# A change to a kernel

A Trainium2 kernel in raw Bass. Each change is traced through the code before it is run; then its result is given, and at the end why.

## The inputs

From the reference program:

~~~python
D_MODEL = 1024
BATCH = 1
SEQ = 256
DEPTH = 2
CTX_LEN = 256
GRID_W = 64
N_EVEN = (DEPTH + 1) // 2
N_ODD = DEPTH // 2
EPS = 1e-6
NEG_INF = -1e30
ATT_HEADS = 8
ATT_KV_HEADS = 2
ATT_GROUP = ATT_HEADS // ATT_KV_HEADS
ATT_HEAD_DIM = 64
WINDOW = 128
ATT_BLOCK = 128
ROPE_BASE = 10000.0
DN_HEADS = 8
DN_HEAD_DIM = 64
DN_WIDTH = DN_HEADS * DN_HEAD_DIM
DN_CONV = 5
DN_CHUNK = 64
HYB_SPLITS = (ATT_HEADS * ATT_HEAD_DIM, ATT_KV_HEADS * ATT_HEAD_DIM, ATT_KV_HEADS * ATT_HEAD_DIM,
              3 * DN_WIDTH, DN_WIDTH, 2 * DN_HEADS, 2 * DN_HEADS)
HYB_IN = sum(HYB_SPLITS)
HYB_MIX = ATT_HEADS * ATT_HEAD_DIM + DN_WIDTH
SSM_D_INNER = 2 * D_MODEL
SSM_HEAD_DIM = 64
SSM_HEADS = SSM_D_INNER // SSM_HEAD_DIM
SSM_GROUPS = 4
SSM_STATE = 128
SSM_CONV = 5
SSM_CHUNK = 128
SSM_CONV_DIM = SSM_D_INNER + 2 * SSM_GROUPS * SSM_STATE
SSM_SPLITS = (SSM_D_INNER, SSM_CONV_DIM, 2 * SSM_HEADS)
SSM_IN = sum(SSM_SPLITS)
FFN_DIM = 2816
FFN_CONV = 3
f32 = jnp.float32
~~~

The reference program's inputs, by name, type and shape:

~~~text
x: float32 [1, 256, 1024]
c: float32 [1, 1024]
ctx: float32 [1, 256, 1024]
c_ctx: float32 [1024]
mod_w: float32 [2, 1024, 6144]
mod_b: float32 [2, 6144]
norm_mix_g: float32 [2, 1024]
norm_ffn_g: float32 [2, 1024]
ffn_up: float32 [2, 1024, 5632]
ffn_conv: float32 [2, 3, 5632]
ffn_down: float32 [2, 2816, 1024]
hyb_w_in: float32 [1, 1024, 2848]
hyb_w_out: float32 [1, 1024, 1024]
att_sink: float32 [1, 8]
dn_conv: float32 [1, 5, 1536]
dn_a_log: float32 [1, 2, 8]
dn_dt_bias: float32 [1, 2, 8]
dn_norm_g: float32 [1, 64]
ssm_w_in: float32 [1, 1024, 5184]
ssm_conv: float32 [1, 5, 3072]
ssm_a_log: float32 [1, 2, 32]
ssm_dt_bias: float32 [1, 2, 32]
ssm_d: float32 [1, 32]
ssm_norm_g: float32 [1, 2048]
ssm_w_out: float32 [1, 2048, 1024]
final_g: float32 [1024]
~~~

## The kernel

This version passes the check below. Parts that the changes do not touch are left out, as marked.

~~~python
from contextlib import ExitStack
import numpy as np
import concourse.bass as bass
from concourse import mybir
ALU = mybir.AluOpType
ACT = mybir.ActivationFunctionType
AXX = mybir.AxisListType.X
F32 = mybir.dt.float32
F32R = mybir.dt.float32r
P = 128
D = 1024
KD = D // P
LC = 256
LL = 256
T = LC + LL
GRID_W = 64
EPS = 1e-6
NEG = -1e30
AH, AKV, HD = 8, 2, 64
# ... lines 20 to 22 left out
DNC = 64
# ... lines 24 to 29 left out
SH = SI // 64
# ... lines 31 to 46 left out
COL = {}
# ... lines 48 to 53 left out
def constants():
# ... lines 55 to 67 left out
    up = np.where(p[None, :] > p[:, None], NEG, 0.0)
# ... lines 69 to 85 left out
    step = np.ones((P, T))
    step[:, ::SC] = 0.0
    last, first = np.zeros((P, P)), np.zeros((P, P))
# ... lines 89 to 94 left out
class Tally:
    def __init__(self, sem):
        self.sem, self.base = sem, 0
    def at(self, n):
        return self.base + n
    def end(self, n):
        self.base += n
    def take(self, n):
        self.base += n
        return Mark(self.sem, self.base - n)
class Mark:
    def __init__(self, sem, base):
        self.sem, self.base = sem, base
    def at(self, n):
        return self.base + n
def take(tallies, counts):
    return tuple(t.take(n) for t, n in zip(tallies, counts))
class Chain:
    def __init__(self, sem):
        self.sem, self.n = sem, 0
    def link(self, eng, ins):
        self.n += 1
        ins.then_inc(self.sem, 1)
        eng.wait_ge(self.sem, self.n)
# ... lines 119 to 121 left out
        self.plan, self.need, self.total, self.issued = [], [], [0, 0], 0
        self.kinds = {"split": 0, "mod": 0, "extra": 0}
    def add(self, kind, parts):
        g = len(self.plan)
        self.plan.append((kind, self.kinds[kind], parts))
        self.kinds[kind] += 1
        self.total[g % 2] += 16 * len(parts)
        self.need.append(self.total[g % 2])
        return g
class Core:
    pass
def hyb_loads(k, w):
    r = w.rearrange("(k p) n -> p k n", p=P)
    s = k.stream
    first = None
    for a in range(2):
        parts = [((par * P, P), r[:, :, (4 * par + 2 * a) * HD:(4 * par + 2 * a) * HD + P]) for par in range(2)]
        g = s.add("split", parts)
        first = g if first is None else first
# ... lines 141 to 144 left out
            s.add("split", [((0, 2 * P), r[:, :, c0 + 2 * P * h:c0 + 2 * P * h + 2 * P])])
    return first
def col_loads(k, w, c0, c1, width=2 * P):
    r = w.rearrange("(k p) n -> p k n", p=P)
# ... lines 149 to 155 stand in the diff
        if c < len(first):
            slots.append(first[c])
# ... lines 158 to 168 stand in the diff
    slots = []
    for s in range(n_slots):
        ahead = [k.stream.add("extra", parts) for parts in extra] if s == n_slots - 1 else None
        slots.append(k.stream.add("split", [("rows", None, r[s])]))
    return slots, ahead
def att_row_loads(k, w, extra):
    slots = []
    for half in (1, 0):
        parts = []
        for par in range(2):
            rows = w[4 * par * HD:(4 * par + 4) * HD, half * 512:half * 512 + 512]
            parts.append(("rows4", par, rows.rearrange("(k p) n -> p k n", p=HD)))
# ... lines 181 to 183 left out
    ahead = [k.stream.add("extra", parts) for parts in extra]
# ... lines 185 to 192 left out
def issue_loads(k, sp, upto):
    s = k.stream
    upto = min(upto, len(s.plan))
    while s.issued < upto:
        g = s.issued
        kind, n, parts = s.plan[g]
        if g >= 2:
# ... lines 200 to 206 left out
            else:
                sp.wait_ge(k.mod_used.sem, m + 1)
        for part in parts:
            if part[0] in ("rows", "rows4"):
                dst = s.raw[:, g % 2, :].rearrange("p (k n) -> p k n", k=4 if part[0] == "rows4" else 2)
                if part[1] is not None:
                    dst = dst[part[1] * HD:part[1] * HD + HD]
                src = part[2]
            else:
                (c0, w), src = part
                dst = s.raw[:, g % 2, :].rearrange("p (k n) -> p k n", k=KD)[:, :, c0:c0 + w]
            sp.dma_start(dst, src).then_inc(s.landed[g % 2], 16)
        s.issued += 1
def await_load(k, eng, g):
    eng.wait_ge(k.stream.landed[g % 2], k.stream.need[g])
def split_hi(k, act, g, width=None):
# ... lines 223 to 227 left out
    act.activation(hi, raw, ACT.Copy).then_inc(k.hi_done.sem, 1)
# ... lines 229 to 237 left out
        ins = act.activation(split_heads(k.whi, n, h, j), raw_heads(k, g, h, j), ACT.Copy)
# ... lines 239 to 245 left out
        ins = dve.tensor_tensor(split_heads(k.wlo, n, h, j), raw_heads(k, g, h, j), split_heads(k.whi, n, h, j).bitcast(F32), ALU.subtract)
# ... lines 247 to 261 left out
    ins = act.activation(k.whi[:, n % 2, w], k.stream.raw[:, g % 2, w], ACT.Copy)
# ... lines 263 to 270 left out
    ins = dve.tensor_tensor(k.wlo[:, n % 2, w], k.stream.raw[:, g % 2, w], k.whi[:, n % 2, w].bitcast(F32), ALU.subtract)
# ... lines 272 to 279 left out
    ins = dve.tensor_tensor(k.wlo[:, n % 2, w], k.stream.raw[:, g % 2, w], k.whi[:, n % 2, w].bitcast(F32), ALU.subtract)
    if h == 1:
        ins.then_inc(k.lo_done.sem, 1)
def extra_hi(k, act, g):
    await_load(k, act, g)
    act.activation(k.xhi[:, k.stream.plan[g][1] % 2, :], k.stream.raw[:, g % 2, :], ACT.Copy).then_inc(k.x_hi_done.sem, 1)
def extra_lo(k, dve, g):
    await_load(k, dve, g)
    e = k.stream.plan[g][1]
    dve.wait_ge(k.x_hi_done.sem, k.x_hi_done.at(e + 1))
    dve.tensor_tensor(k.xlo[:, e % 2, :], k.stream.raw[:, g % 2, :], k.xhi[:, e % 2, :].bitcast(F32), ALU.subtract).then_inc(k.x_lo_done.sem, 1)
def view(k, slot, width):
    if width is None:
# ... lines 293 to 298 stand in the diff
    return k.mod_early_last[half][:, :, :] if g == 3 else k.mod_early[g][:, 4 * half:4 * half + 4, :]
def mod_products(k, pe, m):
    g, half = divmod(m, 2)
    n = mod_batch(g)
    i, last = MOD_BATCHES[n].index(g), len(MOD_BATCHES[n]) - 1
    if g < len(k.mod_early):
        pe.wait_ge(k.mod_in[g], 32)
        w = early_half(k, g, half)
    else:
        load = k.mod_load[m]
        await_load(k, pe, load)
        w = k.stream.raw[:, load % 2, :].rearrange("p (k n) -> p k n", k=4)
    if half == 0 and i == 0 and n > 0:
        pe.wait_ge(k.mod_out, n)
    c = 14 - 2 * i
    for j in range(4):
# ... lines 315 to 320 stand in the diff
def mod_turn(k, pe, n):
    pe.wait_ge(k.mod_rowed, n + 1)
    w = 2 * len(MOD_BATCHES[n])
    for j in range(4):
        mm = pe.matmul(k.pb[7][:, w * j:w * j + w], k.modrow[:, j * P:j * P + P], k.pick[:, 0:w], start=True, stop=True)
    mm.then_inc(k.mod_turned, 1)
def mod_bias(k, dve, n):
# ... lines 328 to 338 stand in the diff
        c = COL["norm_mix_g"] + 4 * r
        gb = k.par[:, c:c + 4].rearrange("p (m s) -> p m s", s=1).to_broadcast([P, 4, 2])
        k.vchain.link(dve, dve.scalar_tensor_tensor(out=k.gain[:, 0, 0, 4 * r:4 * r + 4, :], in0=k.mod[:, 0, 8 + 4 * r:12 + 4 * r, :],
                                                    scalar=1.0, in1=gb, op0=ALU.add, op1=ALU.mult))
        return
    for which, at in enumerate((2, 8)):
        if i <= at < i + ng:
# ... lines 346 to 348 left out
            k.vchain.link(dve, dve.scalar_tensor_tensor(out=k.gain[:, layer, which, :, :], in0=k.mod[:, layer, 4 * at:4 * at + KD, :],
                                                        scalar=1.0, in1=gb, op0=ALU.add, op1=ALU.mult))
def stage_start(k, a, hT, lT, first, xtok, rows, crow, sq, r, xnorm):
    nc = k.nc
    with ExitStack() as st:
# ... lines 354 to 381 left out
        def load_mod(eng, g):
            for half in range(2):
                r = a["mod_w"][0].rearrange("(h k p) n -> h p k n", k=4, p=P)[half]
                eng.dma_start(early_half(k, g, half), r[:, :, g * 512:g * 512 + 512]).then_inc(k.mod_in[g], 16)
# ... lines 386 to 395 left out
        def _(pool):
            pool.memset(k.condpad[:, :, :], 0.0).then_inc(k.s_set, 1)
            pool.memset(k.ones[:, :], 1.0).then_inc(k.s_set, 1)
# ... lines 399 to 404 left out
        def _(act):
# ... lines 406 to 409 left out
            for t, parts in enumerate(ROWS):
                at = 0
                for name, cnt in parts:
# ... lines 413 to 415 left out
                    elif name == "dn_norm_g":
                        for half in range(2):
                            act.dma_start(rows[at:at + 1, t, half * HD:half * HD + HD], a["dn_norm_g"]).then_inc(k.s_rows, 16)
# ... lines 419 to 433 left out
            act.activation(k.condpad[:, :, 14:16].rearrange("p k s -> p s k"),
                           k.pb[6][:, 0:16].rearrange("p (s k) -> p s k", s=2), ACT.Silu).then_inc(k.s_cond, 1)
# ... lines 436 to 443 left out
            act.activation(r[:, :], k.pb[6][:, 0:P], ACT.Sqrt, bias=k.eps[:, 0:1], scale=1.0 / D).then_inc(root_done.sem, 1)
            act.wait_ge(k.s_rows, 16 * k.n_rows)
            act.activation(k.dncol[32:48, 2:3], k.dncol[32:48, 0:1], ACT.Exp).then_inc(k.s_exp, 1)
            act.activation(k.smcol[0:2 * SH, 2:3], k.smcol[0:2 * SH, 0:1], ACT.Exp).then_inc(k.s_exp, 1)
            mod_row(k, act, 0)
            query_hi(k, act, first, 0, k.x_hi_done.sem)
            def high(c):
                act.wait_ge(hl_done.sem, hl_done.at(c + 1))
                act.wait_ge(h_done.sem, h_done.at(c + 1))
                act.activation(hT[:, c, :], h(c), ACT.Copy).then_inc(hi_done.sem, 1)
            act.wait_ge(hl_done.sem, hl_done.at(1))
            for c in range(KD):
# ... lines 456 to 462 left out
                act.activation(h(c)[:, 0:LC], xn(c)[:, 0:LC], ACT.Identity, bias=k.mod[:, 0, c, 0:1],
                               scale=k.gain[:, 0, 0, c, 0:1]).then_inc(h_done.sem, 1)
# ... lines 465 to 470 left out
        def _(pe):
# ... lines 472 to 490 left out
            pe.wait_ge(k.s_cond, 1)
# ... lines 492 to 502 left out
            pe.matmul(head_bank[:, 0:AH + SH], k.ones[0:1, :], k.sinkrow[0:1, :], start=True, stop=True).then_inc(k.s_turn.sem, 1)
# ... lines 504 to 530 left out
        def _(dve):
# ... lines 532 to 551 left out
            for c in range(KD):
                if c == 4:
                    low(3)
                    dve.wait_ge(k.hi_done.sem, k.stream.plan[first][1] + 1)
                    query_lo(k, dve, first, 1, k.lo_done.sem)
                    normed(4)
                    dve.wait_ge(k.s_exp, 2)
# ... lines 559 to 572 left out
            dve.wait_ge(k.hi_done.sem, k.stream.plan[first + 1][1] + 1)
# ... lines 574 to 585 left out
        mm = pe.matmul(out, wh, xh, start=(start and n == 0), stop=False)
# ... lines 587 to 589 left out
        mm = pe.matmul(out, wl, xh, start=False, stop=(stop and n == last))
    return mm
def conv_taps(k, dve, acc, bank, w, taps, n_seg):
    half = taps // 2
# ... lines 594 to 600 left out
        ins = dve.scalar_tensor_tensor(out=ao, in0=bo, scalar=w(j), in1=ao, op0=ALU.mult, op1=ALU.add)
# ... lines 602 to 608 left out
        mm = pe.matmul(out[par * HD:par * HD + HD, :], bc(one, [n, HD]), rows, start=True, stop=True)
# ... lines 610 to 612 left out
def stage_hyb_attention(k, a, d, g0, hT, lT, qkvT, zT, gt, attq, cath, catl):
# ... lines 614 to 616 left out
    with ExitStack() as st:
        def sb(name, shape, dt=F32):
            return st.enter_context(nc.sbuf_tensor(name, shape, dt))
# ... lines 620 to 632 left out
        step = rt[:, :, :].rearrange("p a n -> p (a n)")[0:16, :]
# ... lines 634 to 654 left out
        NP = 16
# ... lines 656 to 674 left out
        def _(pe):
            def gemm(i, half):
# ... lines 677 to 686 left out
                mm = split_matmuls(pe, k.pb[i % 2][0:w, :], [
                    (wh[:, kk, m * P:m * P + w], wl[:, kk, m * P:m * P + w], hT[:, kk, :], lT[:, kk, :]) for kk in range(4 * half, 4 * half + 4)],
                    start=(half == 0), stop=(half == 1), frees=k.w_used.sem if half == 0 and m == 0 and s > 0 else None)
# ... lines 690 to 806 left out
        def _(act):
# ... lines 808 to 811 left out
            def gates():
# ... lines 813 to 885 left out
        def _(dve):
# ... lines 887 to 916 left out
            def gates(i):
# ... lines 918 to 1018 left out
class RowGemm:
    def __init__(self, k, layer, gate, g, n_slots, pairs_of, t0, up=None, opens=False, ynorm=None, parts=1):
# ... lines 1021 to 1024 left out
        self.up, self.opens, self.ynorm = up, opens, ynorm
# ... lines 1026 to 1031 left out
    def pe(self, pe, after=None, first=0):
        k, n = self.k, self.n
        for s in range(first, self.n_slots):
# ... lines 1035 to 1037 left out
            if self.up is not None:
                pe.wait_ge(self.up.gl_done.sem, self.up.gl_done.at(2 * s + 2))
# ... lines 1040 to 1047 left out
            if s == 0 and self.ynorm is not None:
                early, late = (0, 1, 2, 4, 5, 6), (3, 7)
# ... lines 1050 to 1057 left out
            elif s < self.n_slots - 1:
                for q in range(2):
                    for m in (0, 1, 2, 3, 6, 7, 4, 5) if s == 0 and self.up is not None and self.up.paired else range(KD):
                        if s == 0 and q == 0 and m >= 4 and self.up is not None:
                            i = next(i for i in range(2 * KF - 4, 2 * KF) if self.up.bank_at(i) == ROW_BANKS[m])
                            pe.wait_ge(self.up.conv_done.sem, self.up.conv_done.at(i + 1))
                        if s == 0 and q == 0 and m == 3 and self.up is not None and self.up.mods is not None:
                            pe.wait_ge(k.mod_out, mod_batch(self.up.mods // 2) + 1)
# ... lines 1066 to 1103 left out
class OutProduct(RowGemm):
# ... lines 1105 to 1117 left out
    def pe_rest(self, pe, out, after):
        k = self.k
        ctx, lat = slice(0, LC), slice(LC, T)
# ... lines 1121 to 1141 left out
        self.delta(pe, 2, ctx, frees=k.w_used.sem)
# ... lines 1143 to 1145 left out
        self.pe(pe, after, first=3)
class Squares:
    def __init__(self, k, row, sq, acc, sq_done, acc_done):
        self.k, self.row, self.sq, self.acc, self.sq_done, self.acc_done = k, row, sq, acc, sq_done, acc_done
# ... lines 1150 to 1155 left out
    def dve_add(self, dve, j):
# ... lines 1157 to 1159 left out
        first = self.sq[:, 0, :] if j == 1 else self.acc[:, :]
        dve.tensor_tensor(self.acc[:, :], first, self.sq[:, j % 2, :], ALU.add).then_inc(self.acc_done.sem, 1)
# ... lines 1162 to 1166 left out
class Norm:
# ... lines 1168 to 1185 left out
    def act_root(self, act):
        k, rows = self.k, 32 * self.nt
        act.wait_ge(self.sum_done.sem, self.sum_done.at(1))
        act.activation(self.r[0:rows, :], self.sum_bank[0:rows, 0:P], ACT.Sqrt, bias=k.eps[0:rows, 0:1],
                       scale=1.0 / D).then_inc(self.root_done.sem, 1)
# ... lines 1191 to 1263 left out
class PartNorm:
# ... lines 1265 to 1276 left out
    def part(self, x, p, c):
# ... lines 1278 to 1280 left out
    def acc(self, p):
# ... lines 1282 to 1286 left out
    def act_carry(self, act, m):
        row = self.row
        act.wait_ge(row.out_done.sem, row.out_done.at(m + 1))
        act.activation(self.tmp(m), row.bank(m)[:, row.cols(1)], ACT.Copy,
                       scale=self.k.mod[:, row.layer, row.gate * KD + m, self.seg(1):self.seg(1) + 1]).then_inc(self.tmp_done.sem, 1)
# ... lines 1292 to 1304 left out
    def pool_add(self, pool, p, j):
# ... lines 1306 to 1308 left out
        first = self.sq(KD * p) if j == 1 else self.acc(p)
        pool.tensor_tensor(self.acc(p), first, self.sq(KD * p + j), ALU.add).then_inc(self.acc_done.sem, 1)
# ... lines 1311 to 1324 left out
    def act_root(self, act, p):
        k, rows = self.k, 32 * self.nt
        act.wait_ge(self.sum_done.sem, self.sum_done.at(p + 1))
        act.activation(self.b.pr[0:rows, p, :], k.pb[ROW_BANKS[0]][0:rows, 0:P], ACT.Sqrt, bias=k.eps[0:rows, 0:1],
                       scale=1.0 / D).then_inc(self.root_done.sem, 1)
# ... lines 1330 to 1352 left out
    def act_hi(self, act, n):
# ... lines 1354 to 1356 left out
        act.activation(self.part(self.hT, p, c), self.xn(n), ACT.Identity,
                       bias=k.mod[:, self.layer, 3 * self.which * KD + c, s:s + 1]).then_inc(self.hi_done.sem, 1)
    def dve_lo(self, dve, n):
# ... lines 1360 to 1362 left out
        dve.scalar_tensor_tensor(out=self.part(self.lT, p, c), in0=self.xn(n), scalar=k.mod[:, self.layer, 3 * self.which * KD + c, s:s + 1],
                                 in1=self.part(self.hT, p, c).bitcast(F32), op0=ALU.add, op1=ALU.subtract).then_inc(self.lo_done.sem, 1)
# ... lines 1365 to 1409 left out
    def pool(self, pool):
        for j in range(1, 6):
            self.pool_add(pool, 0, j)
        for m in range(KD):
            self.pool_carry(pool, m)
        for j in range(1, 6):
            self.pool_add(pool, 1, j)
# ... lines 1417 to 1432 left out
class FfnUp:
    def __init__(self, k, layer, slots, after, norm, gh, gl, acc, mods=None, paired=False):
        self.mods, self.paired = mods, paired
        self.slots = slots + [after]
        self.k, self.layer, self.norm, self.gh, self.gl, self.acc = k, layer, norm, gh, gl, acc
# ... lines 1438 to 1449 left out
        at = COL["ffn_conv"] + self.layer * 6 * KF + (i // 2) + (i % 2) * KF
        return lambda j: self.k.par[:, at + 2 * KF * j:at + 2 * KF * j + 1]
    def pe(self, pe):
# ... lines 1453 to 1457 left out
        for s in range(2 if self.paired else 1, KF):
            ns = k.stream.plan[self.slots[s]][1]
# ... lines 1460 to 1463 left out
            for m in range(2):
                i = 2 * s + m
                if self.before(i) >= 0:
                    pe.wait_ge(self.conv_done.sem, self.conv_done.at(self.before(i) + 1))
# ... lines 1468 to 1477 stand in the diff
            a = acc[:, (2 * s + 1) % 4, :]
            act.wait_ge(self.conv_done.sem, self.conv_done.at(2 * s + 2))
            act.activation(a, a, ACT.Silu).then_inc(self.silu_done.sem, 1)
        def hi(s):
            act.wait_ge(self.prod_done.sem, self.prod_done.at(s + 1))
            act.activation(self.gh(s), acc[:, (2 * s) % 4, :], ACT.Copy).then_inc(self.gh_done.sem, 1)
        for s in range(KF):
            for n in ((2, 3), (), ())[s] if self.paired and s < 3 else (s + 1,) if s > 0 else ():
# ... lines 1486 to 1491 stand in the diff
            for m in range(2):
# ... lines 1493 to 1503 stand in the diff
            a, b = acc[:, (2 * s) % 4, :], acc[:, (2 * s + 1) % 4, :]
            dve.wait_ge(self.silu_done.sem, self.silu_done.at(s + 1))
            dve.tensor_tensor(a, a, b, ALU.mult).then_inc(self.prod_done.sem, 1)
        def lo(s):
            dve.wait_ge(self.gh_done.sem, self.gh_done.at(s + 1))
            dve.tensor_tensor(self.gl(s), acc[:, (2 * s) % 4, :], self.gh(s).bitcast(F32), ALU.subtract).then_inc(self.gl_done.sem, 1)
        for s in range(KF):
# ... lines 1511 to 1516 left out
            for m in range(2):
                i = 2 * s + m
                dve.wait_ge(self.seed_done.sem, self.seed_done.at(i + 1))
                conv_taps(k, dve, acc[:, i % 4, :], self.bank(i), self.taps(i), 3, self.n // LC).then_inc(self.conv_done.sem, 1)
# ... lines 1521 to 1525 left out
class Final:
# ... lines 1527 to 1554 left out
    def act(self, act):
        k = self.k
        act.activation(k.scratch[0:1, 0:1], k.eps[0:1, 0:1], ACT.Sqrt)
        for m in range(KD):
            self.squares.act_square(act, m)
            g = k.par[:, COL["final_g"] + m:COL["final_g"] + m + 1]
            act.activation(self.xs[:, m, :], k.xT[:, m, LC:T], ACT.Copy, scale=g).then_inc(self.g_done.sem, 1)
# ... lines 1562 to 1567 left out
        for h in range(2):
            act.activation(self.xg[:, 1, h * 512:h * 512 + 512], self.turn_banks[1][h][:, :], ACT.Copy,
                           scale=self.ss[:, 1:2]).then_inc(self.y1_done.sem, 1)
# ... lines 1571 to 1601 left out
def delta_columns(k, st, gt):
    d = Deltas()
    def sb(name, shape):
        return st.enter_context(k.nc.sbuf_tensor(name, shape, F32, side="right"))
# ... lines 1606 to 1614 left out
def delta_buffers(k, d, st):
    nc = k.nc
    def sb(name, shape, dt=F32):
        return st.enter_context(nc.sbuf_tensor(name, shape, dt))
# ... lines 1619 to 1628 left out
def stage_delta_solve(k, d, qkvT, zT, of, ob, hi, lo, row, upto):
# ... lines 1630 to 1634 left out
    LV = 5
    NP = NCH // 2
# ... lines 1637 to 1641 left out
    mods = {it: [] for it in range(NP * LV)}
# ... lines 1643 to 1645 left out
    with ExitStack() as st:
        def sb(name, shape):
            return st.enter_context(nc.sbuf_tensor(name, shape, F32))
        dec = sb("decay", [P, 8, DNC])
        AT, Tm, Om, Xm = d.AT, d.Tm, d.Om, d.Xm
        S = sb("dn_state", [P, 2, 8, DNC])
# ... lines 1652 to 1667 left out
        def at(j):
            return AT[:, j % 4, :, :]
# ... lines 1670 to 1698 left out
        def _(pe):
# ... lines 1700 to 1846 left out
            for n, (name, s) in enumerate(tail):
# ... lines 1848 to 1852 left out
                for m, c in blocks[2 * n - 2:2 * n]:
                    if c == 0 and m < 7:
                        pe.wait_ge(fl_done.sem, fl_done.at(m - 3))
                    elif c == 0:
                        pe.wait_ge(k.lo_done.sem, k.stream.plan[row.g[0]][1] + 1)
                    row.att(pe, m, c)
        @block.scalar
        def _(act):
# ... lines 1861 to 1867 left out
            def keys(j):
                act.wait_ge(kv_done.sem, kv_done.at(j + 1))
                act.activation(d.kvtok[:, ORDER[j], 0, :, :], v8(kv_bank(j)[:, :])[:, 0:4, :], ACT.Copy).then_inc(kc_done.sem, 1)
            def turned(j):
                act.wait_ge(t2_done.sem, t2_done.at(j + 1))
                act.activation(Tm[:, j % 4, :, :], v8(spread_bank(j)[:, :]), ACT.Copy).then_inc(t2c_done.sem, 1)
# ... lines 1874 to 1886 left out
            for pi in range(NP):
                for lv in range(LV):
                    it = pi * LV + lv
                    for l in range(2):
                        e = event(pi, lv, l)
                        act.wait_ge(x_done.sem, x_done.at(e + 1))
                        act.activation(Xm[:, l, :, :], v8(XY(l)[:, :]), ACT.Copy).then_inc(xc_done.sem, 1)
# ... lines 1894 to 1913 left out
                    else:
                        if lv == 0:
                            act.activation(zT[:, :, :], zT[:, :, :], ACT.Silu).then_inc(zs_done.sem, 1)
# ... lines 1917 to 1929 left out
        def _(pool):
# ... lines 1931 to 1937 left out
            def queries(j):
                n = ORDER[j]
                gt = v24(d.grow[:, :, n * DNC:n * DNC + DNC])
# ... lines 1941 to 2110 left out
class DeltaOut:
# ... lines 2112 to 2114 left out
        self.of, self.ob, self.z, self.hi, self.lo = (x[:, :, w] for x in (of, ob, zT, hi, lo))
# ... lines 2116 to 2149 left out
    def dve_scale(self, dve, half):
        k = self.k
        ng = k.par[:, COL["dn_norm_g"]:COL["dn_norm_g"] + 1]
# ... lines 2153 to 2168 left out
class SsmIn:
# ... lines 2170 to 2182 left out
        self.gates = SsdGates(k, b, self)
# ... lines 2184 to 2273 left out
    def act(self, act):
        k, b, chunks, acc = self.k, self.b, self.chunks, self.b.acc
        def seed(i, j):
# ... lines 2277 to 2280 left out
            act.activation(acc[:, j % 4, 0:n], self.bank(i)[:, 0:n], ACT.Copy, scale=self.taps(j)(2)).then_inc(self.seed_done.sem, 1)
        def silu(i, j):
# ... lines 2283 to 2286 left out
            act.activation(self.feature(j), acc[:, j % 4, 0:n], ACT.Silu).then_inc(self.silu_done.sem, 1)
        def tok(j):
            act.wait_ge(self.tr_done.sem, self.tr_done.at(j + 1))
            dst = b.xtok[:, :, j * P:j * P + P] if j < 16 else b.btok[:, :, (j - 16) * P:(j - 16) * P + P]
            act.activation(dst, self.turn_bank(j)[:, :].rearrange("p (t n) -> p t n", t=4), ACT.Copy).then_inc(self.tk_done.sem, 1)
        def gated(c):
            act.wait_ge(self.mm_done.sem, self.mm_done.at(self.z0 + c + 1))
            act.activation(b.zT[:, c, :], self.bank(self.z0 + c)[:, 0:LL], ACT.Silu).then_inc(self.z_done.sem, 1)
        def masked(t):
            act.wait_ge(self.sc_done.sem, self.sc_done.at(t + 1))
            act.activation(b.scm[:, t, :, :], self.state_bank(t)[:, :].rearrange("p (g n) -> p g n", g=SG), ACT.Copy).then_inc(self.scm_done.sem, 1)
        def state(e):
            act.wait_ge(self.xu_done.sem, self.xu_done.at(self.products(e)))
            dr, g = divmod(e, 4)
            act.activation(self.state(dr, 0)[:, g * 512:g * 512 + 512], self.state_bank(e)[:, :], ACT.Copy).then_inc(self.s0_done.sem, 1)
        act.dma_start(b.kc[:, :], self.consts).then_inc(self.gates.s_k.sem, 16)
        for i, (s, m, kind, c) in enumerate(chunks):
# ... lines 2304 to 2326 left out
            if z == 3:
                act.wait_ge(self.blk_done.sem, self.blk_done.at(2))
                act.activation(b.gb[0:64, :, :, :], b.blk[0:64, :, :, :], ACT.Copy).then_inc(self.bh_done.sem, 1)
                act.activation(b.eb[64:P, :, :, :], b.blk[64:P, :, :, :], ACT.Copy).then_inc(self.bh_done.sem, 1)
# ... lines 2331 to 2333 left out
    def dve(self, dve):
        k, b, acc = self.k, self.b, self.b.acc
        def weigh(n):
# ... lines 2337 to 2352 left out
        for i, (s, m, kind, c) in enumerate(self.chunks):
# ... lines 2354 to 2359 left out
            if j is not None:
                n = LL if j >= 20 else T
                dve.wait_ge(self.seed_done.sem, self.seed_done.at(j + 1))
                conv_taps(k, dve, acc[:, j % 4, 0:n], self.bank(i)[:, 0:n], self.taps(j), 5, n // LC).then_inc(self.out_done.sem, 1)
# ... lines 2364 to 2397 left out
    def pool(self, pool):
        b = self.b
        for e in range(8):
            dr, g = divmod(e, 4)
            pool.wait_ge(self.s0_done.sem, self.s0_done.at(e + 1))
            if e >= 2:
                pool.wait_ge(self.s1_done.sem, self.s1_done.at(e - 1))
            ge = heads(b.gcols[:, 3, 2 + dr, dr * SH + 8 * g:dr * SH + 8 * g + 8], 8)
            pool.tensor_tensor(b.tmp[:, e % 2, :].rearrange("p (h n) -> p h n", h=8),
                               self.state(dr, 0)[:, g * 512:g * 512 + 512].rearrange("p (h n) -> p h n", h=8), ge,
                               ALU.mult).then_inc(self.tmp_done.sem, 1)
class SsdGates:
# ... lines 2410 to 2414 left out
        self.step = kc[:, 4 * P:4 * P + T]
# ... lines 2416 to 2421 left out
    def act_exp(self, act):
# ... lines 2423 to 2426 left out
        act.activation(dtf[:, 2, :], dtf[:, 2, :], ACT.Exp, scale=-1.0).then_inc(self.exp_done.sem, 1)
# ... lines 2428 to 2439 left out
    def dve_cumulate(self, dve):
        k, dtf, H2, step = self.k, self.dtf, self.H2, self.step
# ... lines 2442 to 2444 left out
        dve.tensor_tensor_scan(dtf[0:SH, 1, :], step[0:SH, :], dtf[0:SH, 2, :], 0.0, ALU.mult, ALU.add).then_inc(self.g_done.sem, 1)
        dve.tensor_tensor_scan(dtf[SH:H2, 1, ::-1], step[SH:H2, :], dtf[SH:H2, 2, ::-1], 0.0, ALU.mult, ALU.add).then_inc(self.g_done.sem, 1)
# ... lines 2447 to 2493 left out
    def act_constants(self, act):
        k, b, done = self.k, self.b, self.ssm.cr_done
        act.wait_ge(self.s_k.sem, self.s_k.at(16))
        act.activation(b.cr[:, 0:P], k.ident, ACT.Copy).then_inc(done.sem, 1)
        act.activation(b.cr[:, P:3 * P], self.neg, ACT.Copy).then_inc(done.sem, 1)
        act.activation(b.cr[:, 3 * P:3 * P + 16], self.quad, ACT.Copy).then_inc(done.sem, 1)
def heads(ap, n, w=64):
    return bc(ap.rearrange("p (h o) -> p h o", o=1), [P, n, w])
class SsdOut:
    units = [(q, t, dr) for q in range(8) for t in range(2) for dr in range(2)]
    def __init__(self, k, b, S, first, ynorm):
        self.k, self.b, self.S, self.first, self.ynorm = k, b, S, first, ynorm
# ... lines 2506 to 2522 left out
        D, E, Y, S, v4, over = self.D, self.E, self.Y, self.S, self.v4, self.over
# ... lines 2524 to 2576 left out
        D, E, Y, S, v4, over = self.D, self.E, self.Y, self.S, self.v4, self.over
# ... lines 2578 to 2611 left out
    def pool(self, pool):
        k, b, units, NU = self.k, self.b, self.units, len(self.units)
        D, E, Y, S, v4, over = self.D, self.E, self.Y, self.S, self.v4, self.over
        def skip(q):
            for t in range(2):
                if q >= 2:
                    pool.wait_ge(self.ap_done.sem, self.ap_done.at(4 * (q - 1)))
                pool.tensor_tensor(v4(b.xd[:, t, q % 2, :]), v4(b.xtok[:, 2 + t, q * 256:q * 256 + 256]),
                                   bc(k.bcast[:, AH + 4 * q:AH + 4 * q + 4].rearrange("p (h o) -> p h o", o=1), [P, 4, 64]),
                                   ALU.mult).then_inc(self.xd_done.sem, 1)
        skip(0)
        for u in range(0, NU, 2):
            q, t, dr = units[u]
            if t == 0 and q + 1 < 8:
                skip(q + 1)
    def dve(self, dve):
        k, b, units, NU = self.k, self.b, self.units, len(self.units)
        D, E, Y, S, v4, over = self.D, self.E, self.Y, self.S, self.v4, self.over
# ... lines 2630 to 2635 left out
        def weigh(u):
# ... lines 2637 to 2640 left out
            for h in range(4):
                step = b.gcols[:, 1, 2 + t, SH + 4 * q + h:SH + 4 * q + h + 1]
# ... lines 2643 to 2645 left out
        def leave(q):
            dve.wait_ge(self.ap_done.sem, self.ap_done.at(4 * q + 4))
            dve.tensor_tensor(b.y[:, 2 * q:2 * q + 2, :], k.pb[5 + q % 2][:, :].rearrange("p (c n) -> p c n", c=2),
                              b.zT[:, 2 * q:2 * q + 2, :], ALU.mult).then_inc(self.y_done.sem, 1)
# ... lines 2650 to 2660 left out
class YNorm:
# ... lines 2662 to 2674 left out
    def act_root(self, act, p):
        w = slice(p * P, p * P + P)
        act.activation(self.b.rr[:, w], self.k.pb[7][:, w], ACT.Sqrt, bias=self.k.eps[:, 0:1], scale=1.0 / 512).then_inc(self.root_done.sem, 1)
    def act_copy(self, act, p):
        act.wait_ge(self.spread_done.sem, self.spread_done.at(p + 1))
        act.activation(self.b.rs[:, p, :], self.spread_bank()[:, :], ACT.Copy).then_inc(self.copied.sem, 1)
    def act_hi(self, act, c):
        act.wait_ge(self.yn_done.sem, self.yn_done.at(c + 1))
        act.activation(self.yh[:, c // 2, c % 2, :], self.b.yn[:, c % 3, :], ACT.Copy).then_inc(self.hi_done.sem, 1)
# ... lines 2684 to 2699 left out
def stage_layer0_tail(k, a, row0, g_up, g_down, g_ssm, out, h, gh, gl, b):
    nc = k.nc
    with ExitStack() as st:
        norm1 = PartNorm(k, 0, 1, row0, h[0], h[1], b, g_up)
        up = FfnUp(k, 0, g_up, g_down[0], norm1, gh, gl, b.acc, mods=32, paired=True)
# ... lines 2705 to 2712 left out
        def _(pe):
            row0.pe_rest(pe, out, norm1.pe_after)
            up.pe(pe)
# ... lines 2716 to 2718 left out
        def _(act):
            out.act_square(act)
            row0.act_splits(act, 2, 3)
            out.act_root(act)
            extra_hi(k, act, g_up[0])
# ... lines 2724 to 2729 stand in the diff
            extra_hi(k, act, g_ssm[0])
            extra_hi(k, act, g_ssm[1])
            down.act_splits(act, KF // 2 - 1, KF // 2)
            norm2.act(act)
            ssm.act(act)
        @block.vector
        def _(dve):
# ... lines 2737 to 2748 left out
            up.dve(dve)
            down.dve_splits(dve, 1, KF // 2 - 1)
            extra_lo(k, dve, g_ssm[0])
            extra_lo(k, dve, g_ssm[1])
            down.dve_splits(dve, KF // 2 - 1, KF // 2)
            norm2.dve(dve)
            ssm.dve(dve)
# ... lines 2756 to 2761 stand in the diff
def stage_layer1_tail(k, S, g_sout, g_up, g_down, yh, yl, h, gh, gl, b, out):
    nc = k.nc
    with ExitStack() as st:
        ynorm = YNorm(k, b, yh, yl)
# ... lines 2766 to 2768 left out
        up = FfnUp(k, 1, g_up, g_down[0], norm, gh, gl, b.acc)
        down = RowGemm(k, 1, 5, g_down, KF // 2, lambda c: (gh(c), gl(c)), LC, up=up)
        fin = Final(k, down, b.sq, b.acc1, b.xs, b.xg, b.ss)
        block = st.enter_context(nc.Block())
        @block.sync
        def _(sp):
# ... lines 2775 to 2777 left out
            for (c0, w), part in k.ahead:
                sp.dma_start(k.ahead_raw[:, :].rearrange("p (k n) -> p k n", k=KD)[:, :, c0:c0 + w], part).then_inc(k.ahead_in, 16)
# ... lines 2780 to 2795 left out
        def _(act):
# ... lines 2797 to 2807 left out
            act.activation(k.ahead_hi[:, :], k.ahead_raw[:, :], ACT.Copy).then_inc(k.x_hi_done.sem, 1)
# ... lines 2809 to 2853 left out
def build_program(nc, a, out, until=None, dump=None):
    k = Core()
    k.nc = nc
    with ExitStack() as ctx:
        def sb(name, shape, dt=F32, stack=ctx):
            return stack.enter_context(nc.sbuf_tensor(name, shape, dt))
        def sem(name):
            return ctx.enter_context(nc.semaphore(name))
# ... lines 2862 to 2866 left out
        k.mod = sb("mod", [P, 2, 48, 2])
        k.gain = sb("mod_gain", [P, 2, 2, KD, 2])
        k.condpad = ctx.enter_context(nc.sbuf_tensor("cond_padded", [P, KD, 46], F32, side="right"))
        k.modrow = ctx.enter_context(nc.sbuf_tensor("mod_partial_sums", [P, 512], F32, side="right"))
        k.ones = sb("ones", [P, P])
# ... lines 2872 to 2879 left out
        k.pb = [ctx.enter_context(nc.psum_tensor(f"bank{i}", [P, 512], F32)) for i in range(8)]
        k.stream = Stream(raw, [sem(f"w_landed{i}") for i in range(2)])
        k.hi_done, k.lo_done, k.w_used, k.mod_used = (Tally(sem(n)) for n in ("w_hi", "w_lo", "w_used", "mod_used"))
        k.x_hi_done, k.x_lo_done = Tally(sem("w_hi_extra")), Tally(sem("w_lo_extra"))
        k.s_turn, k.s_copy = Tally(sem("setup_turned")), Tally(sem("setup_copied"))
        k.s_in, k.s_rows, k.s_set, k.s_exp, k.s_cond = (sem(n) for n in ("x_in", "rows_in", "set", "exp_cols", "cond_done"))
# ... lines 2886 to 2891 stand in the diff
                if x not in mixer:
                    mixer[x] = Tally(sem(f"mixer_{x}"))
            k.tallies[n] = tuple(mixer[x] if n in MIXER_STAGES else Tally(sem(f"{n}_{x}")) for x in names.split())
        k.n_rows = sum(2 if n == "dn_norm_g" else 1 for r in ROWS for n, _ in r) + 6
        k.mod_rowed, k.mod_turned, k.mod_out = (sem(n) for n in ("mod_rowed", "mod_turned", "mod_out"))
        k.mod_load = [None] * 2 * len(k.mod_in)
        k.stream.kinds["mod"] = len(k.mod_load)
# ... lines 2899 to 2907 stand in the diff
        g_ssm += col_loads(k, a["ssm_w_in"][0], S_X + 4 * P, S_DT)
        g_ssm += col_loads(k, a["ssm_w_in"][0], 0, S_X)
        up1 = a["ffn_up"][1].rearrange("(k p) n -> p k n", p=P)
        g_sout, _ = row_loads(k, a["ssm_w_out"][0], SI // P // 2)
        k.ahead = up_parts(up1, 0)
        g_up1 = pair_loads(k, a["ffn_up"][1], first=(None,))
# ... lines 2914 to 2922 left out
            dump(k, bufs)
            return True
        base = nc.sbuf_base
        def put(name, kb, shape, dt=F32):
            return nc.alloc_sbuf_tensor_at(name, shape, dt, offset=base + int(kb * 1024))
# ... lines 2928 to 2934 stand in the diff
            qkvT = sb("dn_qkv", [P, 12, T], stack=l0)
            with ExitStack() as st:
                attq = sb("att_qkv", [P, 6, T], stack=st)
                hT, lT = acts(st, "h0", KD, T)
                ring(st, "hyb")
                k.mod_early = [put(f"mod_early{g}", 16 * g, [P, KD, 512]) for g in range(3)] + [None]
                k.mod_early_last = [put(f"mod_early3_{h}", 92 + 16 * h, [P, KD // 2, 512]) for h in range(2)]
                with ExitStack() as start:
                    stage_start(k, a, hT, lT, g_hyb, sb("xtok", [P, T // P, D], stack=start), sb("rows", [P, len(ROWS), P], stack=start),
                                sb("cond_rows", [16, P], stack=start), sb("sq", [P, 2, T], stack=start),
                                sb("rstd", [P, P], stack=start),
                                put("x_normed", 52, [P, KD, T]))
# ... lines 2947 to 2951 left out
            with ExitStack() as ds:
# ... lines 2953 to 2959 left out
                stage_delta_solve(k, d, qkvT, zT, of, ob, dnh, dnl, row0, g_out[2] + 1)
                if stop("dscan", of=of, ob=ob):
                    return
        out0 = DeltaOut(k, d, of, ob, zT, dnh, dnl, 1, put("do_sq", 64, [P, 4, LC])[:, :, :], put("do_rs", 68, [16, LC])[:, :],
                        put("do_y", 70, [P, 4, LC])[:, :, :], (k.pb[6], k.pb[6]))
        b = Core()
        k.xhi, k.xlo = put("w_hi_extra", 96, [P, 2, KD * 2 * P], F32R), put("w_lo_extra", 126, [P, 2, KD * 2 * P], F32R)
        b.ptmp = put("part_carry", 144, [P, KD, LC])
        b.psq, b.pacc, b.pxn, b.pr = put("part_sq", 112, [P, 6, LC]), put("part_acc", 118, [P, 2, LC]), put("part_xn", 120, [P, 4, LC]), put("part_r", 124, [P, 2, P])
        h0 = put("h", 64, [P, 2, 2, KD, LC], F32R)
        g1h, g1l = put("ffn0_g_hi_a", 96, [P, 14, T], F32R), put("ffn0_g_lo_a", 124, [P, 14, T], F32R)
# ... lines 2971 to 2977 stand in the diff
        b.dtf, b.gcols = put("ssm_dt", 132, [2 * SH, 3, T]), put("ssm_cols", 138, [P, 5, 4, 2 * SH])
        b.kc, b.lp = put("ssm_consts", 143, [P, 4 * P + T + 20]), put("log1p", 147.25, [2 * SH, T])
        b.S0, b.S1, b.xw, b.tmp = put("ssm_state_ctx", 64, [P, 2, SI]), put("ssm_state_lat", 0, [P, 2, SI]), put("x_weighted", 152, [P, 4, 512]), put("state_decayed", 160, [P, 2, 512])
        b.scm, b.blk, b.gb, b.eb = put("ssm_scores", 147.25, [P, 2, SG, P]), put("g_blocks", 164, [P, 2, 4, P]), put("g_spread", 112, [P, 2, 4, P], F32R), put("exp_g_spread", 116, [P, 2, 4, P], F32R)
        b.cr = put("ssm_consts_r", 168, [P, 3 * P + 16], F32R)
        ssm = stage_layer0_tail(k, a, row0, g_up0, g_down0, g_ssm, out0,
# ... lines 2984 to 2999 left out
        b.acc, b.sq, b.acc1, b.r = put("acc1", 152, [P, 4, LL]), put("norm1_sq", 160, [P, 2, LL]), put("norm1_acc", 162, [P, LL]), put("norm1_r", 168, [P, P])
# ... lines 3001 to 3023 left out
~~~

## The check

Each version is built for the chip and then run in the instruction-level simulator with its race detector on. The run must end, and the outputs must be finite and agree with the reference within bounds. A version can fail by a data race, a semaphore race, a deadlock, NaN or inf, wrong values, a read of memory that it has not written, or a refusal by the build. The simulator fills memory that was never written with NaN and refuses most reads of bytes that still belong to an earlier tile.

## Change 1, to the kernel above

~~~diff
--- before.py
+++ after.py
@@ -149,7 +149,7 @@
     return [k.stream.add("split", [((0, width), r[:, :, c:c + width])]) for c in range(c0, c1, width)]
 def up_parts(r, c):
     return [((0, P), r[:, :, c * P:c * P + P]), ((P, P), r[:, :, F + c * P:F + c * P + P])]
-def pair_loads(k, w, mod=None, g0=0, first=()):
+def pair_loads(k, w, first=()):
     r = w.rearrange("(k p) n -> p k n", p=P)
     slots = []
     for c in range(KF):
@@ -158,11 +158,6 @@
             continue
         slots.append(len(k.stream.plan))
         k.stream.add("split", up_parts(r, c))
-        if mod is not None and 2 <= c < 18:
-            g, h = divmod(c - 2, 2)
-            half = mod.rearrange("(h k p) n -> h p k n", k=4, p=P)[h]
-            k.mod_load.append(len(k.stream.plan))
-            k.stream.add("mod", [("rows4", None, half[:, :, (g0 + g) * 512:(g0 + g) * 512 + 512])])
     return slots
 def row_loads(k, w, n_slots, extra=()):
     r = w.rearrange("(s k p) n -> s p k n", k=2, p=P)
@@ -293,6 +288,7 @@
         return slot
     return slot.rearrange("p (k n) -> p k n", k=KD)[:, :, 0:width]
 MOD_BATCHES = ((0, 2), (1, 3), tuple(range(4, 12)), tuple(range(12, 16)), tuple(range(16, 24)))
+MOD_COLUMNS = 16
 def mod_batch(g):
     return next(n for n, groups in enumerate(MOD_BATCHES) if g in groups)
 def early_half(k, g, half):
@@ -315,6 +311,52 @@
         mm = pe.matmul(k.pb[7][32 * j:32 * j + 32, :], k.condpad[:, 4 * half + j, c:c + 32], w[:, j, :],
                        start=(half == 0 and i == 0), stop=(half == 1 and i == last))
     mm.then_inc(k.mod_used.sem, 1)
+def load_late(k, eng, m):
+    g, half = divmod(m, 2)
+    if g > MOD_COLUMNS or half > 0:
+        eng.wait_ge(k.mod_used.sem, m)
+    c = (g - 12) * 512
+    eng.dma_start(k.mod_late[:, :, :], k.mod_late_w[half][:, :, c:c + 512]).then_inc(k.mod_in[0], 16)
+def await_late(k, eng, m):
+    eng.wait_ge(k.mod_in[0], 32 + 16 * (m - 2 * MOD_COLUMNS + 1))
+def mod_weigh(k, act, m, part):
+    g, half = divmod(m, 2)
+    i, step = g - MOD_COLUMNS, 2 * half + part
+    if part == 0:
+        await_late(k, act, m)
+    if step == 0 and i >= 2:
+        act.wait_ge(k.mod_turned, mod_batch(g) + i - 1)
+    if step > 0 and 3 * i + step - 1 >= 2:
+        n = 3 * i + step - 3
+        act.wait_ge(k.mod_added.sem, k.mod_added.at(n + n // 3 + 1))
+    for j in range(2):
+        dst = k.modacc[:, i % 2, j, :] if step == 0 else k.modtmp[:, (3 * i + step - 1) % 2, j, :]
+        ins = act.activation(dst, k.mod_late[:, 2 * part + j, :], ACT.Copy, scale=k.condpad[:, 4 * half + 2 * part + j, 15:16])
+    if part == 1:
+        ins.then_inc(k.mod_used.sem, 1)
+    else:
+        ins.then_inc(k.mod_half.sem, 1)
+def mod_add(k, pool, g):
+    i = g - MOD_COLUMNS
+    acc = k.modacc[:, i % 2, :, :]
+    for step in range(1, 4):
+        half, part = divmod(step, 2)
+        if part == 1:
+            pool.wait_ge(k.mod_used.sem, 2 * g + half + 1)
+        else:
+            pool.wait_ge(k.mod_half.sem, k.mod_half.at(2 * i + half + 1))
+        if step > 1:
+            pool.wait_ge(k.mod_added.sem, k.mod_added.at(4 * i + step - 1))
+        pool.tensor_tensor(acc, acc, k.modtmp[:, (3 * i + step - 1) % 2, :, :], ALU.add).then_inc(k.mod_added.sem, 1)
+    pool.wait_ge(k.mod_added.sem, k.mod_added.at(4 * i + 3))
+    pool.tensor_tensor(acc[:, 0, :], acc[:, 0, :], acc[:, 1, :], ALU.add).then_inc(k.mod_added.sem, 1)
+def mod_columns(k, pe, g):
+    i = g - MOD_COLUMNS
+    pe.wait_ge(k.mod_added.sem, k.mod_added.at(4 * i + 4))
+    for j in range(4):
+        c = 8 * i + 2 * j
+        mm = pe.matmul(k.pb[7][:, c:c + 2], k.modacc[:, i % 2, 0, j * P:j * P + P], k.ones[:, 0:2], start=True, stop=True)
+    mm.then_inc(k.mod_turned, 1)
 def mod_row(k, act, n):
     act.wait_ge(k.mod_used.sem, 2 * sum(len(b) for b in MOD_BATCHES[:n + 1]))
     act.activation(k.modrow[:, :], k.pb[7][:, :], ACT.Copy).then_inc(k.mod_rowed, 1)
@@ -328,11 +370,12 @@
     groups = MOD_BATCHES[n]
     layer, i = divmod(groups[0], 12)
     ng, step = len(groups), groups[1] - groups[0]
-    dve.wait_ge(k.mod_turned, n + 1)
+    in_columns = groups[0] >= MOD_COLUMNS
+    dve.wait_ge(k.mod_turned, n + (ng if in_columns else 1))
     at, r = COL[f"mod_b{layer}"] + 4 * (i - i % step), i % step
     bias = k.par[:, at:at + 4 * ng * step].rearrange("p (g r j s) -> p r g j s", r=step, j=4, s=1)[:, r, :, :, :].to_broadcast([P, ng, 4, 2])
     mod = k.mod[:, layer, 4 * (i - r):4 * (i - r) + 4 * ng * step, :].rearrange("p (g r j) s -> p r g j s", r=step, j=4)[:, r, :, :, :]
-    turned = k.pb[7][:, 0:8 * ng].rearrange("p (j g s) -> p g j s", j=4, s=2)
+    turned = k.pb[7][:, 0:8 * ng].rearrange("p (g j s) -> p g j s" if in_columns else "p (j g s) -> p g j s", j=4, s=2)
     dve.tensor_tensor(mod, turned, bias, ALU.add).then_inc(k.mod_out, 1)
     if step == 2:
         dve.wait_ge(k.mod_out, n + 1)
@@ -1468,10 +1511,8 @@
                 split_matmuls(pe, by_seg(self.bank(i)), [
                     (wh[:, kk, m * P:m * P + P], wl[:, kk, m * P:m * P + P], hT[:, :, kk, :], lT[:, :, kk, :]) for kk in range(KD)],
                     frees=k.w_used.sem if m == 0 and s != (2 if self.paired else 1) else None).then_inc(self.mm_done.sem, 1)
-                if m == 0 and self.mods is not None and 2 <= s < 18:
-                    mod_products(k, pe, self.mods + s - 2)
-            if self.mods is not None and s == 20:
-                mod_turn(k, pe, mod_batch(self.mods // 2))
+                if m == 0 and self.mods is not None and 4 <= s < 20 and s % 2 == 0:
+                    mod_columns(k, pe, (self.mods + s - 4) // 2)
     def act(self, act):
         k, acc = self.k, self.acc
         def gate(s):
@@ -1486,6 +1527,9 @@
                 split_hi(k, act, self.slots[n])
             if s >= 1:
                 gate(s - 1)
+            weigh = self.mods is not None and 2 <= s < 18
+            if weigh:
+                mod_weigh(k, act, self.mods + s - 2, 0)
             if s >= 2:
                 hi(s - 2)
                 act.wait_ge(self.gl_done.sem, self.gl_done.at(s - 1))
@@ -1493,11 +1537,16 @@
                 i = 2 * s + m
                 act.wait_ge(self.mm_done.sem, self.mm_done.at(i + 1))
                 act.activation(acc[:, i % 4, :], self.bank(i), ACT.Copy, scale=self.taps(i)(1)).then_inc(self.seed_done.sem, 1)
-            if self.mods is not None and s == 18:
-                mod_row(k, act, mod_batch(self.mods // 2))
+                if weigh and m == 0:
+                    mod_weigh(k, act, self.mods + s - 2, 1)
+                    if s < 17:
+                        load_late(k, act, self.mods + s - 1)
         gate(KF - 1)
         hi(KF - 2)
         hi(KF - 1)
+    def pool(self, pool):
+        for g in range(self.mods // 2, self.mods // 2 + 8):
+            mod_add(self.k, pool, g)
     def dve(self, dve):
         k, acc = self.k, self.acc
         def prod(s):
@@ -2724,6 +2773,7 @@
             out.act_high(act)
             extra_hi(k, act, g_up[1])
             row0.act_splits(act, 3, 4)
+            load_late(k, act, up.mods)
             norm1.act(act)
             up.act(act)
             down.act_splits(act, 1, KF // 2 - 1)
@@ -2756,6 +2806,7 @@
         @block.gpsimd
         def _(pool):
             norm1.pool(pool)
+            up.pool(pool)
             norm2.pool(pool)
             ssm.pool(pool)
     return ssm
@@ -2886,6 +2937,9 @@
         k.ahead_in = sem("w_ahead_in")
         k.s_early, k.s_hl, k.mod_in = sem("early_in"), Tally(sem("h_latent")), [sem(f"mod_in{g}") for g in range(4)]
         k.vchain = Chain(sem("vector_chain"))
+        k.mod_half, k.mod_added = Tally(k.s_cond), Tally(k.s_exp)
+        k.mod_half.end(1)
+        k.mod_added.end(2)
         k.tallies, mixer = {}, {}
         for n, names in TALLIES.items():
             for x in names.split() if n in MIXER_STAGES else ():
@@ -2899,9 +2953,10 @@
         g_hyb = hyb_loads(k, a["hyb_w_in"][0])
         mod_loads(k, a["mod_w"][0], 4, 12)
         mod_loads(k, a["mod_w"][1], 0, 4)
+        k.mod_late_w = a["mod_w"][1].rearrange("(h k p) n -> h p k n", k=4, p=P)
         up0, ssm_in = (a[n][0].rearrange("(k p) n -> p k n", p=P) for n in ("ffn_up", "ssm_w_in"))
         g_out, ahead = att_row_loads(k, a["hyb_w_out"][0], [up_parts(up0, c) for c in range(2)])
-        g_up0 = pair_loads(k, a["ffn_up"][0], a["mod_w"][1], 4, first=ahead)
+        g_up0 = pair_loads(k, a["ffn_up"][0], first=ahead)
         g_down0, g_ssm = row_loads(k, a["ffn_down"][0], KF // 2, [[((0, 2 * P), ssm_in[:, :, c:c + 2 * P])] for c in (S_X, S_X + 2 * P)])
         g_ssm.append(len(k.stream.plan))
         k.stream.add("split", [((0, 2 * SH), a["ssm_w_in"][0].rearrange("(k p) n -> p k n", p=P)[:, :, S_DT:SSM_IN])])
@@ -2928,7 +2983,10 @@
         cath, catl = put("cat_att_hi", 0, [P, 4, T], F32R), put("cat_att_lo", 8, [P, 4, T], F32R)
         ctx.enter_context(nc.sbuf_tensor("cat_att_place", [P, 4096], F32))
         zT = ctx.enter_context(nc.sbuf_tensor("dn_z", [P, 4, T], F32, side="right"))
-        gt = ctx.enter_context(nc.sbuf_tensor("dn_gate_rows", [48, 4, T], F32, side="right"))
+        k.modacc = zT[:, :, :].rearrange("p (g j) n -> p g j n", j=2)
+        gates = ctx.enter_context(nc.sbuf_tensor("dn_gate_rows", [P, 4, T], F32, side="right"))
+        gt = gates[0:48]
+        k.mod_late = gates
         d = delta_columns(k, ctx, gt)
         d.kc = put("dn_consts", 64, [P, d.n_kc])
         with ExitStack() as l0:
@@ -2971,7 +3029,7 @@
         g2h, g2l = put("ffn0_g_hi_b", 0, [P, 8, T], F32R), put("ffn0_g_lo_b", 16, [P, 8, T], F32R)
         b.acc, b.sq, b.acc1, b.r = put("acc", 152, [P, 4, T]), put("norm_sq", 160, [P, 2, T]), put("norm_acc", 164, [P, T]), put("norm_r", 166, [P, P])
         b.xn = put("norm_xn", 160, [P, 3, T])
-        k.modrow = put("mod_row", 160, [P, 512])
+        k.modtmp = put("mod_products", 160, [P, 2, 2, 512])
         b.xf = put("ssm_x", 160, [P, 4, T])
         b.xtok, b.zT = put("ssm_x_tok", 0, [P, 4, SI]), put("ssm_z", 96, [P, 16, LL])
         b.BT, b.btok, b.CT = put("ssm_BT", 112, [P, SG, T]), put("ssm_b_tok", 120, [P, 4, SG * SN]), put("ssm_CT", 128, [P, SG, LL])
~~~

### Trace

1. The diff, hunk by hunk.
- `pair_loads` loses its `mod` parts; the stream plan no longer carries sixteen "mod" loads.
- `MOD_COLUMNS = 16` is added.
- New functions: `load_late` (ACT DMA into `k.mod_late`, semaphore `mod_in[0]`), `mod_weigh` (ACT into `modacc`/`modtmp`, semaphores `mod_half`, `mod_used`), `mod_add` (Pool, `mod_added`), `mod_columns` (PE into bank 7, `mod_turned`).
- `mod_bias` waits for `n + ng` and reads `(g j s)` for batch 4.
- `FfnUp.pe`, `act` and a new `pool` call these; `stage_layer0_tail` issues the first load and runs `up.pool`.
- `mod_half` and `mod_added` reuse `s_cond` and `s_exp`, with bases 1 and 2.
- `modacc` is a view of `zT`; `mod_late` is the gate-rows tensor widened from 48 partitions to 128; `modtmp` is put at 160 KB, 8 KB long, replacing `mod_row`.

2. Do the load counts agree? For m=32 (g=16, half 0) `load_late` has no wait; c=(16-12)*512=2048. For m=47, c=5632 and the slice ends at 6144=12*512. `mod_in[0]` stands at 32 after two early halves; `await_late` asks 48 for m=32, 64 for m=33 and 288 for m=47. The load of m waits for `mod_used` >= m, so only one late DMA is in flight. The Trainium skill warns about two DMAs sharing a semaphore; that does not arise among these.

3. `mod_used`: groups 0 to 15 give 32 increments, and ACT adds one per half at part 1, so m=32 gives 33. Pool step 1 of g=16 waits 33 and step 3 waits 34. `mod_half` for step 2 of i=0 waits base 1 plus 2, met by the part 0 of m=33. Pool step 1 also relies on the step-0 write of `modacc`, which is earlier on ACT, a strict FIFO queue, than the instruction that raises `mod_used`. These counts agree.

4. `mod_added`: four per group. Product q=3i+step-1 reuses slot q%2 and needs the add of q-2. For i=1, step 1: q=3, n=1, wait 1+0+1=2, the second add of group 16. For i=7, step 3: q=23, n=21, wait 21+7+1=29, the first add of i=7 (4*7+1). `modacc` for i=2 waits `mod_turned` >= 4+1, which the columns of i=0 give. These are right.

5. PE: `mod_columns` at s=4,6,...,18 gives g=16..23. Group 16 needs the halves weighed at ACT s=2 and s=3. ACT at s=3 waits on products of i=6,7 at most, which PE issued before s=4. No cycle shows there. Columns 8i+2j end at 64; each matmul has `start=True, stop=True` and nothing accumulates, so clearing the bank's bits loses no data. `mod_turned` reaches 4+8=12, the wait in `mod_bias`. The output is [128,2] from a [128,128] stationary slice, legal in F32. Bank 7 beside other users depends partly on left-out lines.

6. Legality: the Pool `tensor_tensor` operands are SBUF only. The ACT scale is a [P,1] SBUF column of `condpad`, column 15. The old turn through `pick` is replaced by two equal columns from `ones`; column 15 alone is used for groups 16 to 23, and the SiLU writes columns 14 and 15. Two equal conditioning columns are therefore assumed; whether segments 0 and 1 share a conditioning row is decided in lines left out.

7. Are the bytes of `mod_late`, `modacc` and `modtmp` free during `up`? `put` places at a fixed offset over `base`, so no stack check separates it from right-side tensors. What is live together in the layer-0 `up`, per partition:
- `g1h`, `g1l`: 14*512*4 = 28 KB each, 56 KB.
- `g2h`, `g2l`: 16 KB each, 32 KB.
- `h`: 2*2*8*256*4 = 32 KB.
- `b.acc`: 8 KB.
- `k.whi`, `k.wlo`: two slots of 2048 words each, 32 KB.
- `k.stream.raw`: two slots of 2048 words, 16 KB.
- `k.xT`: 8*512*4 = 16 KB.
- new: `modtmp` 8 KB, `modacc` 8 KB, `mod_late` 8 KB.
The sum is 216 KB before `mod`, `par` and `condpad`. The Trainium skill gives about 208 KB usable on trn2. Before the change the last three were one 2 KB row, so the old sum was 194 KB plus small tensors, which fits.

8. Which bytes overlap? Counting from the top: `condpad` 1472, `modrow` 2048, `zT` 8192 and the gate rows 8192 bytes lie on the right. With `raw` and `xT` (32768), `mod` 768, `gain` 256 and `ones` 512 the total is 54208. From 212992 that leaves 158784 bytes, 155.06 KB, of put space below the gate rows at most. The declarations of `raw` and `xT` are left out; whichever side they take, the sum is the same. `put("acc", 152, [P, 4, T])` ends at 163840, at least 5056 bytes inside the gate rows. `put("mod_products", 160, ...)` ends at 172032, while `zT` starts at most at 166976, so it overlaps `modacc` as well. The old code was safe here because the gate rows and `zT` were dead after `DeltaOut`.

9. Could some wait still order these accesses? `load_late(k, act, up.mods)` issues the DMA before `norm1.act`. ACT first waits for it in `mod_weigh` at s=2, through `await_late`. At s=0 and s=1 ACT writes `acc[:, i % 4, :]` for i=0..3, waiting only on `mm_done`, and DVE's `conv_taps` reads and writes the same bytes waiting on `seed_done`. None waits on `mod_in[0]`. So the DMA write and the `acc` seed have no order. The later slots of `acc` occupy the high end of the range, which is the part that overlaps at the least estimate.
The next loads are the same: m=33 is issued at s=2 between the seeds, while DVE works on `acc` slots that the DMA writes over.

10. Other places, briefly. Widening the gate rows to 128 partitions costs no space, since the allocator reserves those bytes on all partitions. The reads of `zT` by `DeltaOut` precede `up` through row0 and norm1. `modtmp` against `ssm_x` is ordered through the PE columns and later `mm_done` waits.

11. Weighing: the semaphore arithmetic closes throughout. The space does not: the gate rows' bytes, reused as `mod_late`, cannot be apart from `acc` at 152 KB, and `modtmp` reaches `zT`. The earliest effect would be the first late DMA against the first seeds of `acc`, unordered, which a race detector should report before wrong values could reach an output. The doubt lies in the left-out declarations and the exact usable size. The forecast is a data race.

Verdict before the run: it fails with a data race (chance of passing: 27 in 100).

### Result

The version failed with a data race.

~~~text
RaceCondition: Single-core race (core 0)
WRITE(part_carry_6484) without proper synchronization with prior op WRITE(dn_gate_rows) that updates mod_in0 to 48, but this WRITE only waited on mod_in0 >= 32. The prior op is SDMA packets on HWDGE queue of Activation (qActDynamicHW) engines 0,1,2,3,4,5,6,7,8,9,10,11,12,13,14,15 (#22 on engine 0).
Prior Instruction I-10357 : ACT DMACopy out=[dt.float32@dn_gate_rows_set:[[2048, 128], [512, 4], [1, 512]]] in=[dt.float32@in_mod_w_set+6293504:[[6144, 128], [786432, 4], [1, 512]]] queue=qActDynamicHW mode=Copy oob_is_err=True cce_op=AluOpType.bypass single_packet=False ant_dge_precooked=True  update:S[mod_in0]+=16
Current Instruction I-10384 : ACT Activation wait:S[row_out]>=7 out=[dt.float32@part_carry_6484_set+1536:[[2048, 128], [1, 256]]] in=[dt.float32@bank0_set+256:[[512, 128], [1, 256]], 0, dt.float32@mod_set+45:[[192, 128], [1, 1]], 0] func=ActivationFunctionType.Copy  update:S[pnorm_tmp]++1
~~~

## Trying a fix

Steps 8 and 9 found it: the first `load_late` DMA (I-10357, `mod_in0` to 48) fills `dn_gate_rows` beneath live `put` tensors. The message meets it earlier, at `part_carry_6484`+1536, slot 6, 150 KB. Both `mod_late` and `modacc` need 8 KB outside live tensors.

~~~diff
--- before.py
+++ after.py
@@ -2774,6 +2774,6 @@
             extra_hi(k, act, g_up[1])
             row0.act_splits(act, 3, 4)
+            norm1.act(act)
             load_late(k, act, up.mods)
-            norm1.act(act)
             up.act(act)
             down.act_splits(act, 1, KF // 2 - 1)
@@ -2984,8 +2984,5 @@
         ctx.enter_context(nc.sbuf_tensor("cat_att_place", [P, 4096], F32))
         zT = ctx.enter_context(nc.sbuf_tensor("dn_z", [P, 4, T], F32, side="right"))
-        k.modacc = zT[:, :, :].rearrange("p (g j) n -> p g j n", j=2)
-        gates = ctx.enter_context(nc.sbuf_tensor("dn_gate_rows", [P, 4, T], F32, side="right"))
-        gt = gates[0:48]
-        k.mod_late = gates
+        gt = ctx.enter_context(nc.sbuf_tensor("dn_gate_rows", [48, 4, T], F32, side="right"))
         d = delta_columns(k, ctx, gt)
         d.kc = put("dn_consts", 64, [P, d.n_kc])
@@ -3031,4 +3028,5 @@
         b.xn = put("norm_xn", 160, [P, 3, T])
         k.modtmp = put("mod_products", 160, [P, 2, 2, 512])
+        k.mod_late, k.modacc = put("mod_late", 8, [P, 4, 512]), put("mod_acc", 24, [P, 2, 2, 512])
         b.xf = put("ssm_x", 160, [P, 4, T])
         b.xtok, b.zT = put("ssm_x_tok", 0, [P, 4, SI]), put("ssm_z", 96, [P, 16, LL])
~~~

At 8 to 16 and 24 to 32 KB lie slots 4 to 7 of `g2h` and `g2l`, likely first written by `hi(18)` at s=20, after the columns of group 23 at s=18. Issuing the first load after `norm1.act` puts it behind `row_out`, hence behind the readers of `catl`. `mod_products` ends at 168 KB, likely just below `condpad`. The left-out slot mapping and `mod_bias` call remain the risk; a pass is more likely than not. Chance of passing: 71 in 100.

The patched version passed the check.

The pass confirms that `mod_late` at 8 to 16 KB and `modacc` at 24 to 32 KB, with the first load after `norm1.act`, leave no race that the check finds. The patch cures the fault and gives up the first load's overlap with norm1. The slot order of `g2h`, `condpad` starting above 168 KB, and the waits on `row_out` inside `norm1.act` that put the load behind the readers of `catl` rest partly on left-out lines. No run tested a hunk alone, and the patched version was not run on a chip.

## Why change 1 failed

The rule comes from the message: two writes to the same bytes need an order, and `act_carry` waits only on `row_out`, never for the DMA's full count. The Trainium skill agrees: a DMA's data has landed only when its semaphore is full, and an engine's queue does not order it. Before the change nothing wrote or read the gate rows after `DeltaOut`, so the fixed offsets of `put` could run over them.

A chip would be harmed (not run): even a landed load would have bytes overwritten by the carry before `mod_weigh` reads at s=2.

The trace in hindsight. The forecast was right. Step 8 decided it: the bound of 158784 bytes puts the gate rows inside the `put` space, and step 9 found no wait on the late DMA. Step 11 is false in "the first late DMA against the first seeds of `acc`": `norm1.act` comes before `up.act`, and its write of `part_carry` is reported first. The other recounted numbers hold (54208, 158784, 5056, 166976, 29, 288). Steps 7 and 8 took `raw` and `xT` from left-out declarations; the message bears out the overlap. Step 7's 216 KB counts `g2h` and `g2l` as live throughout; the patched version fits because their upper halves are likely idle until s=20. The second fault, `modtmp` over `modacc`, was reported by no run and is absent from the patched version, where they lie at 160 and 24 KB. Step 6 reads the two equal `ones` columns as assuming equal conditioning columns, and that does not follow. The new code puts the value of column 15 in both segments, which is also right where layer 1 uses only segment 1 of these groups. The outputs of the patched version agree with the reference, but that does not show the two conditioning columns equal; that only segment 1 is used is likely, since the layer-1 tail works on the latent half, and its uses of `k.mod` are mostly left out.

To carry over. When a dead tensor's bytes are reused, check every buffer that can lie over them and is read or written between the first new write, here the issue of the DMA, and the last read of the new data. Each such access needs an order against the new ones, and none may overwrite the new data before that last read. Buffers of the stages before the consuming one count too.
